# A change to a kernel

A Trainium2 kernel in Tile. Each change is traced through the code before it is run; then its result is given, and at the end why.

## The inputs

From the reference program:

~~~python
D_MODEL = 1024
BATCH = 1
SEQ = 256
DEPTH = 2
CHUNK = 64
N_MIXERS = 2
D_FF = 256 * ((8 * D_MODEL // 3 + 255) // 256)
RMS_EPS = 1e-6
L2_EPS = 1e-6
SC_WIDTH = 3
GDN_HEAD_DIM = 128
GDN_K_HEADS = D_MODEL // 128
GDN_V_HEADS = 2 * GDN_K_HEADS
GDN_KEY_DIM = GDN_K_HEADS * GDN_HEAD_DIM
GDN_VAL_DIM = GDN_V_HEADS * GDN_HEAD_DIM
GDN_CONV_WIDTH = 4
GDN_CONV_DIM = 2 * GDN_KEY_DIM + GDN_VAL_DIM
GDN_IN_DIM = GDN_CONV_DIM + GDN_VAL_DIM + 2 * GDN_V_HEADS
N_SC_LAYERS = (DEPTH + 1) // 2
N_GDN_LAYERS = DEPTH // 2
N_NORMS = 6
kernel_name = "hybrid_shortconv_gdn_macaron_trunk"
_drawn_inputs = setup_inputs
def setup_inputs(seed: int = 0) -> dict:
    key = jax.random.key(seed)
    ks = jax.random.split(key, 16)
    f32 = jnp.float32
    d = D_MODEL
    x = jax.random.normal(ks[0], (BATCH, SEQ, d), f32)
    norm_g = 1.0 + 0.02 * jax.random.normal(ks[1], (DEPTH, N_NORMS, d), f32)
    ffn_w_gate_up = jax.random.normal(ks[2], (DEPTH, 2, d, 2 * D_FF), f32) * d ** -0.5
    ffn_w_down = jax.random.normal(ks[3], (DEPTH, 2, D_FF, d), f32) * D_FF ** -0.5
    sc_w_in = jax.random.normal(ks[4], (N_SC_LAYERS, d, 3 * d), f32) * d ** -0.5
    sc_conv_w = jax.random.normal(ks[5], (N_SC_LAYERS, SC_WIDTH, d), f32) * SC_WIDTH ** -0.5
    sc_w_out = jax.random.normal(ks[6], (N_SC_LAYERS, d, d), f32) * d ** -0.5
    gdn_w_in = jax.random.normal(ks[7], (N_GDN_LAYERS, d, GDN_IN_DIM), f32) * d ** -0.5
    gdn_conv_w = jax.random.normal(ks[8], (N_GDN_LAYERS, GDN_CONV_WIDTH, GDN_CONV_DIM), f32) * GDN_CONV_WIDTH ** -0.5
    gdn_a_log = jnp.log(jax.random.uniform(ks[9], (N_GDN_LAYERS, GDN_V_HEADS), f32, 1.0, 16.0))
    gdn_dt_bias = 1.0 + 0.1 * jax.random.normal(ks[10], (N_GDN_LAYERS, GDN_V_HEADS), f32)
    gdn_norm_w = 1.0 + 0.02 * jax.random.normal(ks[11], (N_GDN_LAYERS, GDN_HEAD_DIM), f32)
    gdn_w_out = jax.random.normal(ks[12], (N_GDN_LAYERS, GDN_VAL_DIM, d), f32) * GDN_VAL_DIM ** -0.5
    return {"x": x, "norm_g": norm_g, "ffn_w_gate_up": ffn_w_gate_up, "ffn_w_down": ffn_w_down,
            "sc_w_in": sc_w_in, "sc_conv_w": sc_conv_w, "sc_w_out": sc_w_out,
            "gdn_w_in": gdn_w_in, "gdn_conv_w": gdn_conv_w, "gdn_a_log": gdn_a_log,
            "gdn_dt_bias": gdn_dt_bias, "gdn_norm_w": gdn_norm_w, "gdn_w_out": gdn_w_out}
def setup_inputs(seed=0):
    import zlib
    import numpy as np
    out = dict(_drawn_inputs(seed))
    spreads = {}
    factors = {'gdn_dt_bias': 57.936, 'gdn_norm_w': 25.236, 'gdn_a_log': 8.0}
    for name, (base, spread) in spreads.items():
        noise = np.random.default_rng([zlib.crc32(name.encode()), seed]).standard_normal(out[name].shape)
        drawn = base * np.exp(spread * noise) if base else spread * noise
        out[name] = __import__('jax').numpy.asarray(drawn.astype(out[name].dtype))
    for name, factor in factors.items():
        out[name] = (out[name] * factor).astype(out[name].dtype)
    return out
~~~

## The kernel

This version passes the check below.

~~~python
from contextlib import ExitStack, nullcontext
import concourse.bass as bass
import concourse.tile as tile
from concourse import mybir
from concourse._compat import with_exitstack
F32 = mybir.dt.float32
F32R = mybir.dt.float32r
AF = mybir.ActivationFunctionType
ALU = mybir.AluOpType
PSUM = bass.MemoryType.PSUM
P = 128
T = 256
NT = 2
D = 1024
KD = D // P
DFF = 2816
NSLAB = DFF // 256
NVH = 16
NG = 4
B32 = 32
EPS = 1e-6
LAG = 6
SPLIT = 1024
HEAD = 2
HEAD0 = 1
NW = 8
NRAW = 3
NSMALL = 22
NBIG = 8
NROW = 3
KQ_WAIT = 3
INV_WAIT = 37
V_WAIT = 4
SCAN_WAIT = 2
ORD = "00111222"
GORD = "00012222"
GSPLIT = 1024
TPOS = 1
DEFER = 4
DEFER0 = 0
ZW1 = 3
ZW2 = 2
SC0 = 3
GUACT = 1
@with_exitstack
def trunk_kernel(ctx: ExitStack, tc: tile.TileContext, x, norm_g, w_gu, w_dn, sc_in, sc_cw, sc_out,
                 gdn_h0, gdn_h1, gdn_a0, gdn_a1, gdn_a2, gdn_v, gdn_z, gdn_cw, gdn_al, gdn_dt, gdn_nw, gdn_out, eye, upper, slower, out, stop=None):
    nc = tc.nc
    V, S, G, PE = nc.vector, nc.scalar, nc.gpsimd, nc.tensor
    const = ctx.enter_context(tc.tile_pool(name="const", bufs=1))
    wp = ctx.enter_context(tc.tile_pool(name="wp", bufs=NW))
    rp = ctx.enter_context(tc.tile_pool(name="rp", bufs=NRAW))
    hp = ctx.enter_context(tc.tile_pool(name="hp", bufs=NSMALL))
    bp = ctx.enter_context(tc.tile_pool(name="bp", bufs=NBIG))
    sp = ctx.enter_context(tc.tile_pool(name="sp", bufs=2))
    ps_acc = ctx.enter_context(tc.tile_pool(name="ps_acc", bufs=4, space=PSUM))
    ps = ctx.enter_context(tc.tile_pool(name="ps", bufs=4, space=PSUM))
    h = [const.tile([P, D], F32, name=f"h{t}") for t in range(NT)]
    for r in (slice(0, 512), slice(512, D)):
        nc.sync.dma_start(h[0][:, r], x[0][:, r])
    ident = const.tile([P, P], F32, name="ident")
    tri_u = const.tile([P, P], F32, name="tri_u")
    tri_s = const.tile([P, P], F32, name="tri_s")
    mhalf = const.tile([P, 8], F32, name="mhalf")
    G.memset(mhalf, -0.5)
    phalf = const.tile([P, 4], F32, name="phalf")
    G.memset(phalf, 0.5)
    def gamma_row(layer, j):
        g = row("gamma")
        nc.sync.dma_start(g, norm_g[layer, j].partition_broadcast(P))
        return g
    class Ticker:
        def __init__(self):
            self.now, self.chains = 0, []
        def start(self, gen, delay=0):
            self.chains.append([self.now + delay, gen])
        def tick(self):
            self.now += 1
            for c in list(self.chains):
                if c[0] <= self.now:
                    try:
                        c[0] = self.now + next(c[1])
                    except StopIteration:
                        self.chains.remove(c)
    tk = Ticker()
    def unit(src, split=SPLIT, after=None):
        n = src.shape[-1]
        raw = rp.tile([P, n], F32, name="raw")
        nc.sync.dma_start(raw, src)
        hi = wp.tile([P, n], F32R, name="whi")
        lo = wp.tile([P, n], F32R, name="wlo")
        for c in range(0, n, split):
            r = slice(c, min(n, c + split))
            with tc.issue_after(after[0]) if after else nullcontext():
                S.activation(hi[:, r], raw[:, r], AF.Copy)
            with tc.issue_after(after[1]) if after else nullcontext():
                V.tensor_tensor(lo[:, r], raw[:, r], hi[:, r], ALU.subtract)
        return hi, lo
    def row(name):
        return sp.tile([P, D], F32, name=name, tag="row", bufs=NROW)
    def slab(shape, dtype, name):
        return hp.tile(shape, dtype, name=name, tag="slab")
    def big(shape, dtype, name):
        return bp.tile(shape, dtype, name=name, tag="big")
    marks = {}
    def load_slab(src, split=SPLIT, order=None):
        us = []
        for q in range(src.shape[0]):
            m = marks[0][int(order[q])] if order else None
            us.append(unit(src[q], 512 if h1[0] and q == 0 else split, m))
            if h1[0] and q == 2:
                nc.sync.dma_start(h[1], x[1])
                h1[0] = False
        return us
    h1 = [True]
    def rstd_of(parts, each=None):
        n = len(parts)
        ss = sp.tile([P, 3], F32, name="ss", bufs=4)
        for i, src in enumerate(parts):
            junk = sp.tile([P, 512], mybir.dt.bfloat16, name="junk", bufs=1)
            sq = S.activation(junk[:, 0:src.shape[-1]], src, AF.Square, scale=1.0 / 32.0, accum_out=ss[:, i:i + 1])
            if each is not None:
                each(i)
        if n == 3:
            G.tensor_scalar(ss[:, 1:2], ss[:, 0:1], ss[:, 1:2], None, ALU.add)
        r = sp.tile([P, 1], F32, name="rstd", bufs=4)
        G.tensor_scalar(r, ss[:, n - 1:n], ss[:, n - 2:n - 1], EPS, ALU.add, ALU.add)
        G.tensor_tensor(r, r, mhalf[:, 0:1], ALU.pow)
        return r, sq.ins
    HALVES = (slice(0, 512), slice(512, D))
    def halves(ap):
        return [ap[:, r] for r in HALVES]
    def pre_norm(t, xh, xl, g):
        r, sq = rstd_of(halves(h[t]))
        xs = row("xs")
        for o, i, gi in zip(halves(xs), halves(h[t]), halves(g)):
            st = V.scalar_tensor_tensor(o, i, r, gi, ALU.mult, ALU.mult).ins
        def turn(after=None):
            for b, o in enumerate(halves(xs)):
                pt = ps.tile([P, 4, P], F32, name="mm")
                with tc.issue_after(after) if after else nullcontext():
                    for k in range(4):
                        PE.transpose(pt[:, k, :], o[:, k * P:(k + 1) * P], ident)
                dh = xh[:, t, 4 * b:4 * b + 4, :]
                a = S.activation(dh, pt, AF.Copy).ins
                v = V.tensor_tensor(xl[:, t, 4 * b:4 * b + 4, :], pt, dh, ALU.subtract).ins
            marks[t] = (None, (sq, st), (a, v))
        return turn
    def post_norm(t, acc, g, dst=None):
        u = row("xs")
        def scale(i):
            a, r = acc[i]
            V.tensor_tensor(u[:, r], a, g[:, r], ALU.mult)
        if dst is None:
            scale(1)
            rstd, sq = rstd_of([a for a, _ in acc])
            scale(0)
        else:
            rstd, sq = rstd_of([a for a, _ in acc], scale)
        for r in HALVES:
            st = V.scalar_tensor_tensor(h[t][:, r], u[:, r], rstd, h[t][:, r], ALU.mult, ALU.add).ins
            if dst is not None:
                nc.sync.dma_start(dst[:, r], h[t][:, r])
        return sq, st
    both = []
    def new_xT():
        x2 = sp.tile([P, 2, NT, KD, P], F32R, name="x2", bufs=1)
        both.append(x2)
        return x2[:, 0], x2[:, 1]
    def act_group(pt, w, t, xh, xl, defer=0):
        per = KD // len(w)
        width = w[0][0].shape[-1] // per
        def part(k):
            c = slice((k % per) * width, (k % per + 1) * width)
            return w[k // per][0][:, c], w[k // per][1][:, c]
        for k in range(KD + defer):
            if k < KD:
                hi, lo = part(k)
                PE.matmul(pt, lhsT=xh[:, t, k, :], rhs=hi, start=(k == 0), stop=False)
                PE.matmul(pt, lhsT=xh[:, t, k, :], rhs=lo, start=False, stop=False)
            if k >= defer:
                j = k - defer
                PE.matmul(pt, lhsT=xl[:, t, j, :], rhs=part(j)[0], start=False, stop=(j == KD - 1))
                if j % 2:
                    tk.tick()
    def head_slabs(ws, xh, xl, evac, mid, defer=DEFER):
        late = None
        for t in range(NT):
            if t == 1:
                mid()
            for i, w in enumerate(ws):
                n = w[0][0].shape[-1] * len(w) // KD
                pt = ps.tile([P, n], F32, name="mm")
                act_group(pt, w, t, xh, xl, 0 if i else defer)
                if late is not None:
                    late()
                late = evac(t, i, pt)
        return late
    def stat_group(ptile, w, col, xh, xl):
        per = KD // len(w)
        width = w[0][0].shape[-1] // per
        for k in range(KD):
            c = (k % per) * width + col
            hi = w[k // per][0][:, c:c + P]
            lo = w[k // per][1][:, c:c + P]
            PE.matmul(ptile, lhsT=hi, rhs=xh[:, :, k, :], start=(k == 0), stop=False)
            PE.matmul(ptile, lhsT=hi, rhs=xl[:, :, k, :], start=False, stop=False)
            PE.matmul(ptile, lhsT=lo, rhs=xh[:, :, k, :], start=False, stop=(k == KD - 1))
            if k % 4 == 3:
                tk.tick()
    def wide_group(w, col):
        pt = ps.tile([P, 2, T], F32, name="mm")
        xx = both[-1]
        per = KD // len(w)
        width = w[0][0].shape[-1] // per
        for k in range(KD):
            c = (k % per) * width + col
            hi = w[k // per][0][:, c:c + P]
            lo = w[k // per][1][:, c:c + P]
            PE.matmul(pt, lhsT=hi, rhs=xx[:, :, :, k, :], start=(k == 0), stop=False)
            PE.matmul(pt[:, 1, :], lhsT=lo, rhs=xx[:, 0, :, k, :], start=False, stop=(k == KD - 1))
            if k % 4 == 3:
                tk.tick()
        return pt
    def total(pt, dst):
        c = sp.tile([P, T], F32, name="corr")
        S.activation(c, pt[:, 1, :], AF.Copy)
        V.tensor_tensor(dst, pt[:, 0, :], c, ALU.add)
    def out_proj(srcs, yh, yl, finish, last, lag=LAG):
        n = len(srcs)
        acc = [[(ps_acc.tile([P, 512], F32, name="acc"), r) for r in HALVES] for _ in range(NT)]
        if last:
            b = ps.tile([P, 512], F32, name="mm")
            acc[1][1:] = [(acc[1][1][0][:, 0:256], slice(512, 768)), (b[:, 0:256], slice(768, D))]
        ws = {}
        def step(t, c, parts=None):
            hi, lo = ws[c]
            for o, r in parts or acc[t]:
                PE.matmul(o, lhsT=yh(c, t), rhs=hi[:, r], start=(c == 0), stop=False)
                PE.matmul(o, lhsT=yh(c, t), rhs=lo[:, r], start=False, stop=False)
                i = PE.matmul(o, lhsT=yl(c, t), rhs=hi[:, r], start=False, stop=(c == n - 1)).ins
            tk.tick()
            return i
        turn = None
        for c in range(n + lag):
            if c < n:
                ws[c] = unit(srcs[c])
                step(0, c)
                if c == n - 1:
                    turn = finish(0, acc[0])
            if c >= lag and not (last and c >= n):
                i = step(1, c - lag)
                if c == n + lag - 1 - TPOS and turn:
                    turn(i)
        if last:
            for part in acc[1]:
                for c in range(n - lag, n):
                    step(1, c, [part])
        def mid():
            turn = finish(1, acc[1])
            if turn:
                turn()
        return mid
    def ffn_proj(layer, ab, xh, xl, mid, head=HEAD):
        src = w_gu[layer, ab]
        hh, hl = [None] * NSLAB, [None] * NSLAB
        def alloc(s):
            if s < NBIG:
                b = big([P, 2, 2, T], F32R, "hb")
                hh[s], hl[s] = b[:, 0], b[:, 1]
            else:
                hh[s] = slab([P, 2, T], F32R, "hh")
                hl[s] = slab([P, 2, T], F32R, "hl")
        for s in range(head):
            alloc(s)
        def evac_head(t, s, pt):
            sg = sp.tile([P, 256], F32, name="sg")
            S.activation(sg, pt[:, 0:256], AF.Silu)
            hf = sp.tile([P, 256], F32, name="hf")
            V.tensor_tensor(hf, sg, pt[:, 256:512], ALU.mult)
            def late():
                tp = ps.tile([P, 2, P], F32, name="mm")
                for j in range(2):
                    PE.transpose(tp[:, j, :], hf[:, j * P:(j + 1) * P], ident)
                dh = hh[s][:, :, t * P:(t + 1) * P]
                S.activation(dh, tp, AF.Copy)
                V.tensor_tensor(hl[s][:, :, t * P:(t + 1) * P], tp, dh, ALU.subtract)
            return late
        late = head_slabs([load_slab(src[s], SPLIT, (ORD if layer + ab else "0222")[4 * s:]) for s in range(head)], xh, xl, evac_head, mid,
                          DEFER if layer + ab else DEFER0)
        for s in range(head, NSLAB):
            alloc(s)
            w = load_slab(src[s])
            for j in range(2):
                pg = wide_group(w, j * P)
                pu = wide_group(w, 256 + j * P)
                if late is not None:
                    late()
                    late = None
                sg = sp.tile([P, T], F32, name="sg")
                total(pg, sg)
                S.activation(sg, sg, AF.Silu)
                hf = sp.tile([P, T], F32, name="hf")
                total(pu, hf)
                V.tensor_tensor(hf, sg, hf, ALU.mult)
                S.activation(hh[s][:, j, :], hf, AF.Copy)
                V.tensor_tensor(hl[s][:, j, :], hf, hh[s][:, j, :], ALU.subtract)
        return slab_view(hh), slab_view(hl)
    def slab_view(hs):
        return lambda c, t: hs[c // 2][:, c % 2, t * P:(t + 1) * P]
    def sc_proj(xh, xl, mid):
        hh, hl, cv = [], [], []
        cw = const.tile([P, KD, 3], F32, name="cw")
        nc.sync.dma_start(cw, sc_cw)
        for s in range(4):
            cv.append(slab([P, 2, T], F32, "cv"))
        def evac_head(t, s, pt):
            sg = sp.tile([P, 256], F32, name="sg")
            S.activation(sg, pt[:, 0:256], AF.Copy)
            hf = sp.tile([P, 256], F32, name="hf")
            V.tensor_tensor(hf, sg, pt[:, 256:512], ALU.mult)
            def late():
                tp = ps.tile([P, 2, P], F32, name="mm")
                for j in range(2):
                    PE.transpose(tp[:, j, :], hf[:, j * P:(j + 1) * P], ident)
                S.activation(cv[s][:, :, t * P:(t + 1) * P], tp, AF.Copy)
            return late
        y = []
        late = head_slabs([load_slab(sc_in[s], SPLIT, ORD[4 * s:]) for s in range(HEAD)], xh, xl, evac_head, mid)
        def conv(s):
            yc = slab([P, 2, T], F32, "yc")
            for j in range(2):
                ch = 2 * s + j
                V.tensor_scalar(yc[:, j, :], cv[s][:, j, :], cw[:, ch, 2:3], None, ALU.mult)
                for k in (1, 2):
                    V.scalar_tensor_tensor(yc[:, j, k:], cv[s][:, j, 0:T - k], cw[:, ch, 2 - k:3 - k],
                                           yc[:, j, k:], ALU.mult, ALU.add)
            y.append(yc)
        for s in range(4):
            if s >= HEAD:
                w = load_slab(sc_in[s])
                for j in range(2):
                    pc = wide_group(w, j * P)
                    pv = wide_group(w, 256 + j * P)
                    sg = sp.tile([P, T], F32, name="sg")
                    total(pc, sg)
                    hf = sp.tile([P, T], F32, name="hf")
                    total(pv, hf)
                    V.tensor_tensor(cv[s][:, j, :], sg, hf, ALU.mult)
                    if late is not None:
                        late()
                        late = None
                        for i in range(HEAD):
                            conv(i)
                conv(s)
        for s in range(2):
            w = load_slab(sc_in[4 + s])
            for i in range(2):
                ab = big([P, 2, 2, T], F32R, "hb")
                a, b = ab[:, 0], ab[:, 1]
                hh.append(a)
                hl.append(b)
                hf = sp.tile([P, 2, T], F32, name="yb")
                for j in range(2):
                    total(wide_group(w, (2 * i + j) * P), hf[:, j, :])
                V.tensor_tensor(hf, y[2 * s + i], hf, ALU.mult)
                S.activation(a, hf, AF.Copy)
                V.tensor_tensor(b, hf, a, ALU.subtract)
        return slab_view(hh), slab_view(hl)
    def gdn_proj(xh, xl, mid):
        nc.sync.dma_start(tri_u, upper)
        nc.sync.dma_start(tri_s, slower)
        cw = const.tile([P, 32, 4], F32, name="gcw")
        nc.sync.dma_start(cw, gdn_cw)
        nw = const.tile([P, 1], F32, name="gnw")
        nc.sync.dma_start(nw, gdn_nw)
        al = const.tile([P, NVH], F32, name="al")
        nc.sync.dma_start(al, gdn_al.partition_broadcast(P))
        dtb = const.tile([P, NVH], F32, name="dtb")
        nc.sync.dma_start(dtb, gdn_dt.partition_broadcast(P))
        def small(name, n=2 * NVH):
            return const.tile([P, n], F32, name=name)
        ba = small("ba", 4 * NVH).rearrange("p (t n) -> p t n", t=NT)
        beta = small("beta").rearrange("p (t n) -> p t n", t=NT)
        g = small("glog").rearrange("p (t n) -> p t n", t=NT)
        dec = [[None] * NG for _ in range(NT)]
        etail = small("etail", NVH)
        eg = small("eg", NVH)
        def bc(ap, n):
            return ap.unsqueeze(1).broadcast_to([P, n, ap.shape[-1]])
        def side_bank():
            return (ps if tail[0] else ps_acc).tile([P, 4, P], F32, name="mm" if tail[0] else "acc")
        tail = [False]
        def gates():
            def sm(name):
                return sp.tile([P, NT, NVH], F32, name=name, bufs=1)
            a, u, e, z, q = sm("ga"), sm("gb"), sm("gc"), sm("gd"), sm("ge")
            G.tensor_tensor(a, ba[:, :, NVH:], bc(dtb, NT), ALU.add)
            G.tensor_scalar(u, a, 0.0, -2.0, ALU.max, ALU.mult)
            G.tensor_tensor(e, a, u, ALU.add)
            S.activation(e, e, AF.Exp)
            S.activation(al, al, AF.Exp)
            S.activation(beta, ba[:, :, 0:NVH], AF.Exp, scale=-1.0)
            V.tensor_scalar(z, e, 2.0, None, ALU.add)
            V.reciprocal(z, z)
            V.tensor_tensor(z, z, e, ALU.mult)
            V.tensor_tensor(u, z, z, ALU.mult)
            V.tensor_scalar(q, u, 1.0 / 19.0, None, ALU.mult)
            for k in (17, 15, 13, 11, 9, 7, 5, 3):
                V.scalar_tensor_tensor(q, q, 1.0 / k, u, ALU.add, ALU.mult)
            V.scalar_tensor_tensor(q, q, 1.0, z, ALU.add, ALU.mult)
            V.tensor_scalar(a, a, 0.0, None, ALU.max)
            V.scalar_tensor_tensor(q, q, 2.0, a, ALU.mult, ALU.add)
            V.scalar_tensor_tensor(g, q, -1.0, bc(al, NT), ALU.mult, ALU.mult)
            G.tensor_scalar(beta, beta, 1.0, None, ALU.add)
            V.reciprocal(beta, beta)
            pg = side_bank().rearrange("p a b -> p (a b)")[:, 0:2 * NVH].rearrange("p (t n) -> p t n", t=NT)
            PE.matmul(pg[:, 0, :], lhsT=tri_s, rhs=g[:, 0, :], start=True, stop=True)
            PE.matmul(pg[:, 1, :], lhsT=tri_u, rhs=g[:, 1, :], start=True, stop=True)
            S.activation(etail, pg[:, 0, :], AF.Exp)
            S.activation(eg, pg[:, 1, :], AF.Exp)
        def decays():
            gus = []
            for gi in range(NG):
                gu = big([P, NT, 4, P], F32, "gu")
                for t in range(NT):
                    if 2 * gi + t < GUACT:
                        for hv in range(4):
                            S.activation(gu[:, t, hv, :], tri_u, AF.Copy, scale=g[:, t, 4 * gi + hv:4 * gi + hv + 1])
                        continue
                    V.tensor_tensor(gu[:, t], bc(tri_u, 4),
                                    g[:, t, 4 * gi:4 * gi + 4].unsqueeze(2).broadcast_to([P, 4, P]), ALU.mult)
                gus.append(gu)
            while not convs:
                yield 1
            for gi in range(NG):
                for t in range(NT):
                    pd = side_bank()
                    PE.matmul(pd, lhsT=tri_s, rhs=gus[gi][:, t], start=True, stop=True)
                    d = slab([P, 4, P], F32, "dec")
                    last_exp[0] = S.activation(d, pd, AF.Exp).ins
                    G.affine_select(d, d, pattern=[[0, 4], [1, P]], compare_op=ALU.is_ge, fill=0.0, base=0,
                                    channel_multiplier=-1)
                    dec[t][gi] = d
                if gi % 2:
                    yield 1
            dec_done[0] = True
            while convs:
                kq_silu(*convs.pop(0))
        dec_done, convs = [False], []
        last_exp = [None]
        def silu(o, i):
            with tc.issue_after(last_exp[0]):
                S.activation(o, i, AF.Silu)
        kq = [None] * KD
        kq1 = [None] * KD
        ktok = const.tile([P, KD, P], F32, name="ktok")
        KQ = [[None] * NT for _ in range(NG)]
        Dsc, nk, eq, wt = [None] * NG, [None] * NG, [None] * NG, [None] * NG
        Ld = row("blk").rearrange("p (a b) -> p a b", a=B32)
        def conv(dst, src, ch):
            S.activation(dst, src, AF.Copy, scale=cw[:, ch, 3:4])
            for j in (1, 2, 3):
                V.scalar_tensor_tensor(dst[:, j:], src[:, 0:T - j], cw[:, ch, 3 - j:4 - j],
                                       dst[:, j:], ALU.mult, ALU.add)
        raws, kq_time = {}, [0] * KD
        def kq_raw(kh, c, src):
            if kh not in raws:
                raws[kh] = slab([P, 2, T], F32, "kq")
            conv(raws[kh][:, c, :], src, c * KD + kh)
            if c == 1:
                if dec_done[0]:
                    kq_silu(kh, raws[kh])
                else:
                    convs.append((kh, raws[kh]))
        def kq_silu(kh, t_):
            silu(t_, t_)
            kq[kh], kq_time[kh] = t_, tk.now
        def kq_chain():
            for gi in range(NG):
                ss = sp.tile([P, NT, 2, 2], F32, name="kss", bufs=2)
                k1 = slab([P, 2, 2, P], F32, "kq1")
                pkq = []
                for i in range(2):
                    kh = 2 * gi + i
                    while kq[kh] is None or tk.now < kq_time[kh] + KQ_WAIT:
                        yield 1
                    tp = side_bank().rearrange("p (t c) d -> p t c d", t=NT)
                    for t in range(NT):
                        for c in range(2):
                            PE.transpose(tp[:, t, c, :], kq[kh][:, c, t * P:(t + 1) * P], ident)
                    pk = side_bank().rearrange("p (t c) d -> p t c d", t=NT)
                    for t in range(NT):
                        PE.matmul(pk[:, t, :, :], lhsT=kq[kh][:, 0, t * P:(t + 1) * P],
                                  rhs=kq[kh][:, :, t * P:(t + 1) * P], start=True, stop=True)
                    pkq.append(pk)
                    S.activation(ktok[:, kh, :], tp[:, 0, 0, :], AF.Copy)
                    S.activation(k1[:, i, :, :], kq[kh][:, :, P:], AF.Copy)
                    kq1[kh] = k1[:, i, :, :]
                    for t in range(NT):
                        for c in range(2):
                            junk = sp.tile([P, 512], mybir.dt.bfloat16, name="junk", bufs=1)
                            S.activation(junk[:, 0:P], tp[:, t, c, :], AF.Square, accum_out=ss[:, t, c, i:i + 1])
                    yield 1
                while dec[1][gi] is None:
                    yield 1
                G.tensor_scalar(ss, ss, EPS, None, ALU.add)
                rk = sp.tile([P, NT, 2], F32, name="rk", bufs=2)
                V.reciprocal(rk, ss[:, :, 0, :])
                dd = small(f"dsc{gi}", 8).rearrange("p (t n) -> p t n", t=NT)
                for t in range(NT):
                    G.tensor_tensor(dd[:, t, :].rearrange("p (k v) -> p k v", k=2),
                                    beta[:, t, 4 * gi:4 * gi + 4].rearrange("p (k v) -> p k v", k=2),
                                    rk[:, t, :].unsqueeze(2).broadcast_to([P, 2, 2]), ALU.mult)
                for t in range(NT):
                    m = big([P, 4, 2, P], F32, "KQ")
                    for hv in range(4):
                        V.scalar_tensor_tensor(m[:, hv, :, :], pkq[hv // 2][:, t, :, :], dd[:, t, hv:hv + 1],
                                               bc(dec[t][gi][:, hv, :], 2), ALU.mult, ALU.mult)
                    KQ[gi][t] = m
                    for b in range(4):
                        r = slice(b * B32, (b + 1) * B32)
                        o = Ld[r, :, 8 * gi + t:8 * gi + t + 7:2].rearrange("p i v -> p v i")
                        i_ = m[r, :, 0, b * B32:(b + 1) * B32]
                        S.activation(o, i_, AF.Copy)
                n = small(f"nk{gi}", 4).rearrange("p (t n) -> p t n", t=NT)
                G.tensor_tensor(n, ss[:, :, 0, :], phalf.rearrange("p (t n) -> p t n", t=NT), ALU.pow)
                q = small(f"eq{gi}", 4).rearrange("p (t n) -> p t n", t=NT)
                G.tensor_scalar(q, ss[:, :, 1, :], 128.0 * EPS, None, ALU.mult)
                w = small(f"wt{gi}", 4)
                G.tensor_tensor(w, etail[:, 4 * gi:4 * gi + 4], dd[:, 0, :], ALU.mult)
                Dsc[gi], nk[gi], eq[gi], wt[gi] = dd, n, q, w
                yield 1
            tk.start(invert())
        inv_done = [False] * NG
        def invert():
            LL = row("blk").rearrange("p (a b) -> p a b", a=B32)
            V.transpose(LL, Ld)
            X = row("blk").rearrange("p (a b) -> p a b", a=B32)
            G.memset(X, 0.0)
            G.memset(X.rearrange("p i c -> p (i c)")[:, 0:B32 * B32:B32 + 1], 1.0)
            for j in range(B32 - 1):
                n, m = B32 - 1 - j, j + 1
                tmp = sp.tile([P, 256], F32, name="sg")
                tv = tmp[:, 0:n * m].rearrange("p (i c) -> p i c", i=n)
                V.tensor_tensor(tv, LL[:, j + 1:, j:j + 1].broadcast_to([P, n, m]),
                                X[:, j:j + 1, 0:m].broadcast_to([P, n, m]), ALU.mult)
                V.tensor_tensor(X[:, j + 1:, 0:m], X[:, j + 1:, 0:m], tv, ALU.subtract)
            Xd = row("blk").rearrange("p (a b) -> p a b", a=B32)
            V.transpose(Xd.rearrange("p h c -> p c h"), X.rearrange("p i c -> p c i"))
            Yd = row("blk").rearrange("p (a b) -> p a b", a=B32)
            V.transpose(Yd.rearrange("p h i -> p i h"), X)
            T1 = row("blk").rearrange("p (a b) -> p a b", a=B32)
            for gi in range(NG):
                for t in range(NT):
                    for b in range(4):
                        r = slice(b * B32, (b + 1) * B32)
                        G.tensor_copy(KQ[gi][t][r, :, 0, r], Yd[r, 8 * gi + t:8 * gi + t + 7:2, :])
            yield INV_WAIT
            for half in range(2):
                hs = slice(16 * half, 16 * half + 16)
                gis = (2 * half, 2 * half + 1)
                E = {}
                for gi in gis:
                    E[gi] = slab([P, 8, 64], F32, "E64")
                    for b in range(2):
                        r = slice(b * B32, (b + 1) * B32)
                        G.tensor_copy(E[gi][r, :, r], Xd[r, 8 * gi:8 * gi + 8, :])
                    G.memset(E[gi][0:B32, :, B32:], 0.0)
                pt = side_bank().rearrange("p a (b c) -> p (a b) c", c=B32)
                for x in range(16):
                    ht = 16 * half + x
                    m = KQ[ht // 8][ht % 2]
                    for b in (0, 2):
                        r0, r1 = slice(b * B32, (b + 1) * B32), slice((b + 1) * B32, (b + 2) * B32)
                        PE.matmul(pt[r1, x, :], lhsT=m[r0, (ht // 2) % 4, 0, r1], rhs=Xd[r0, ht, :],
                                  start=True, stop=True)
                for b in (1, 3):
                    r = slice(b * B32, (b + 1) * B32)
                    S.activation(T1[r, hs, :], pt[r], AF.Copy)
                yield 1
                py = side_bank().rearrange("p a (b c) -> p (a b) c", c=B32)
                for x in range(16):
                    ht = 16 * half + x
                    for b in (0, 2):
                        r0, r1 = slice(b * B32, (b + 1) * B32), slice((b + 1) * B32, (b + 2) * B32)
                        PE.matmul(py[r0, x, :], lhsT=T1[r1, ht, :], rhs=Yd[r1, ht, :], start=True, stop=True)
                    PE.matmul(py[B32:64, x, :], lhsT=Yd[B32:64, ht, :], rhs=T1[B32:64, ht, :], start=True, stop=True)
                for gi in gis:
                    x0 = 8 * (gi % 2)
                    S.activation(E[gi][B32:64, :, 0:B32], py[B32:64, x0:x0 + 8, :], AF.Copy, scale=-1.0)
                    for t in range(NT):
                        for b in (0, 2):
                            r0, r1 = slice(b * B32, (b + 1) * B32), slice((b + 1) * B32, (b + 2) * B32)
                            S.activation(KQ[gi][t][r0, :, 0, r1], py[r0, x0 + t:x0 + t + 7:2, :], AF.Copy, scale=-1.0)
                yield 1
                lo, up = slice(0, 64), slice(64, P)
                for gi in gis:
                    pz = side_bank().rearrange("p a (b c) -> p (a b) c", c=64)
                    for x in range(8):
                        PE.matmul(pz[up, x, :], lhsT=KQ[gi][x % 2][lo, x // 2, 0, up], rhs=E[gi][lo, x, :],
                                  start=True, stop=True)
                    S.activation(E[gi][up], pz[up], AF.Copy)
                yield 1
                for gi in gis:
                    pw = side_bank().rearrange("p a (b c) -> p (a b) c", c=64)
                    for x in range(8):
                        PE.matmul(pw[lo, x, :], lhsT=E[gi][up, x, :], rhs=KQ[gi][x % 2][up, x // 2, 0, up],
                                  start=True, stop=True)
                    for t in range(NT):
                        S.activation(KQ[gi][t][lo, :, 0, up], pw[lo, t:t + 7:2, :], AF.Copy, scale=-1.0)
                    inv_done[gi] = True
        nv = [None] * NG
        def v_pair(gi, i, pt, tiles):
            vc = sp.tile([P, 2, T], F32, name="yb")
            for j in range(2):
                conv(vc[:, j, :], pt[:, j, :], 16 + 4 * gi + 2 * i + j)
            silu(vc, vc)
            yield V_WAIT
            tp = ps.tile([P, NT, 2, P], F32, name="mm")
            for t in range(NT):
                for j in range(2):
                    PE.transpose(tp[:, t, j, :], vc[:, j, t * P:(t + 1) * P], ident)
            for t in range(NT):
                S.activation(tiles[t][:, 2 * i:2 * i + 2, :], tp[:, t, :, :], AF.Copy,
                             scale=nk[gi][:, t, i:i + 1])
            if i == 1:
                nv[gi] = tiles
        oS = [[None] * NG for _ in range(NT)]
        osc = [[None] * NG for _ in range(NT)]
        def solve(gi, t, r):
            pu = side_bank()
            for hv in range(4):
                PE.matmul(pu[:, hv, :], lhsT=KQ[gi][t][:, hv, 0, :], rhs=r[:, hv, :], start=True, stop=True)
            y = slab([P, 4, P], F32, "ysol")
            S.activation(y, pu, AF.Copy)
            yield SCAN_WAIT
            return y
        def intra(gi, t, y):
            po = side_bank()
            for hv in range(4):
                PE.matmul(po[:, hv, :], lhsT=KQ[gi][t][:, hv, 1, :], rhs=y[:, hv, :],
                          start=True, stop=True)
            return po
        def out_scale(gi, t, o):
            ss = sp.tile([P, 4], F32, name="oss", bufs=2)
            for hv in range(4):
                junk = sp.tile([P, 512], mybir.dt.bfloat16, name="junk", bufs=1)
                S.activation(junk[:, 0:P], o[:, hv, :], AF.Square, accum_out=ss[:, hv:hv + 1])
            r = small(f"osc{gi}_{t}", 4)
            G.tensor_scalar(ss, ss, 1.0 / 128.0, None, ALU.mult)
            G.tensor_tensor(r.rearrange("p (k v) -> p k v", k=2), ss.rearrange("p (k v) -> p k v", k=2),
                            eq[gi][:, t, :].unsqueeze(2).broadcast_to([P, 2, 2]), ALU.add)
            G.tensor_tensor(r, r, mhalf[:, 0:4], ALU.pow)
            osc[t][gi] = r
            oS[t][gi] = o
        def scan(gi):
            while nv[gi] is None or not inv_done[gi]:
                yield 1
            yield SC0
            y = yield from solve(gi, 0, nv[gi][0])
            yw = row("yw")[:, 0:4 * P].rearrange("p (a b) -> p a b", a=4)
            for hv in range(4):
                V.tensor_scalar(yw[:, hv, :], y[:, hv, :], wt[gi][:, hv:hv + 1], None, ALU.mult)
            po = intra(gi, 0, y)
            o = slab([P, 4, P], F32, "oS")
            S.activation(o, po, AF.Copy)
            yield SCAN_WAIT
            pS = side_bank()
            for i in range(2):
                PE.matmul(pS[:, 2 * i:2 * i + 2, :], lhsT=ktok[:, 2 * gi + i, :], rhs=yw[:, 2 * i:2 * i + 2, :],
                          start=True, stop=True)
            St = row("St")[:, 0:4 * P].rearrange("p (a b) -> p a b", a=4)
            S.activation(St, pS, AF.Copy)
            out_scale(gi, 0, o)
            yield SCAN_WAIT
            pp, pq = side_bank(), side_bank()
            for c, dst in ((0, pp), (1, pq)):
                for i in range(2):
                    PE.matmul(dst[:, 2 * i:2 * i + 2, :], lhsT=kq1[2 * gi + i][:, c, :],
                              rhs=St[:, 2 * i:2 * i + 2, :], start=True, stop=True)
            r = row("rsol")[:, 0:4 * P].rearrange("p (a b) -> p a b", a=4)
            o = slab([P, 4, P], F32, "oS")
            for hv in range(4):
                c = slice(4 * gi + hv, 4 * gi + hv + 1)
                V.scalar_tensor_tensor(r[:, hv, :], pp[:, hv, :], eg[:, c], nv[gi][1][:, hv, :],
                                       ALU.mult, ALU.subtract)
            for hv in range(4):
                c = slice(4 * gi + hv, 4 * gi + hv + 1)
                S.activation(o[:, hv, :], pq[:, hv, :], AF.Copy, scale=eg[:, c])
            yield SCAN_WAIT
            y = yield from solve(gi, 1, r)
            po = intra(gi, 1, y)
            V.tensor_tensor(o, o, po, ALU.subtract)
            out_scale(gi, 1, o)
        hh = [[None] * NG for _ in range(NT)]
        hl = [[None] * NG for _ in range(NT)]
        def z_chain(gi, t, zs):
            while osc[t][gi] is None:
                yield 1
            yield ZW1
            for hv in range(4):
                V.scalar_tensor_tensor(zs[:, hv, :], oS[t][gi][:, hv, :], osc[t][gi][:, hv:hv + 1], zs[:, hv, :],
                                       ALU.mult, ALU.mult)
            yield ZW2
            tp = ps.tile([P, 4, P], F32, name="mm")
            for hv in range(4):
                PE.transpose(tp[:, hv, :], zs[:, hv, :], ident)
            ab = big([P, 2, 4, P], F32R, "hb")
            a, b = ab[:, 0], ab[:, 1]
            S.activation(a, tp, AF.Copy, scale=nw)
            V.scalar_tensor_tensor(b, tp, nw, a, ALU.mult, ALU.subtract)
            hh[t][gi], hl[t][gi] = a, b
        def z_group(gi):
            w = load_slab(gdn_z[gi])
            for t in range(NT):
                pt = ps.tile([P, 512], F32, name="mm")
                act_group(pt, w, t, xh, xl)
                zs = slab([P, 4, P], F32, "zs")
                silu(zs, pt.rearrange("p (h d) -> p h d", h=4))
                tk.start(z_chain(gi, t, zs))
        craw = [slab([P, 2, T], F32, "craw") for _ in range(4)]
        order = [(kh, c) for kh in range(KD) for c in range(2)]
        heads = [order[0:3], order[3:7]]
        def evac_head(t, s, pt):
            n = len(heads[s])
            if s == 0:
                S.activation(ba[:, t, :], pt[:, 0:2 * NVH], AF.Copy)
                pt = pt[:, 2 * NVH:]
                if t == 1:
                    gates()
                    tk.start(decays())
            tok = sp.tile([P, 4, P], F32, name="yb")
            S.activation(tok[:, 0:n, :], pt.rearrange("p (h d) -> p h d", h=n), AF.Copy)
            def late():
                tp = ps.tile([P, 4, P], F32, name="mm")
                for i in range(n):
                    PE.transpose(tp[:, i, :], tok[:, i, :], ident)
                for i, (kh, c) in enumerate(heads[s]):
                    S.activation(craw[kh][:, c, t * P:(t + 1) * P], tp[:, i, :], AF.Copy)
            return late
        def head_tail(late):
            yield 1
            late()
            for kh, c in order[0:7]:
                kq_raw(kh, c, craw[kh][:, c, :])
        tk.start(head_tail(head_slabs([load_slab(gdn_h0, GSPLIT, GORD), load_slab(gdn_h1, GSPLIT, GORD[4:])], xh, xl, evac_head, mid, 0)))
        tk.start(kq_chain())
        pt = None
        for src, tiles in ((gdn_a0, order[7:11]), (gdn_a1, order[11:15]), (gdn_a2, order[15:16])):
            w = load_slab(src)
            for i, (kh, c) in enumerate(tiles):
                if i % 2 == 0:
                    pt = ps.tile([P, 2, T], F32, name="mm")
                stat_group(pt[:, i % 2, :], w, i * P, xh, xl)
                kq_raw(kh, c, pt[:, i % 2, :])
        def v_group(gi):
            w = load_slab(gdn_v[gi])
            tiles = [slab([P, 4, P], F32, "nv") for _ in range(NT)]
            tk.start(scan(gi))
            for i in range(2):
                pt = ps.tile([P, 2, T], F32, name="mm")
                for j in range(2):
                    stat_group(pt[:, j, :], w, (2 * i + j) * P, xh, xl)
                tk.start(v_pair(gi, i, pt, tiles))
        for gi in range(NG - 1):
            z_group(gi)
        for gi in range(NG):
            v_group(gi)
        z_group(NG - 1)
        tail[0] = True
        def view(hs):
            def get(c, t):
                while hs[t][c // 4] is None:
                    tk.tick()
                return hs[t][c // 4][:, c % 4, :]
            return get
        return view(hh), view(hl)
    seq = []
    for layer in range(2):
        seq += [(layer, 0, 'ffn', 0), (layer, 2, 'mix', None), (layer, 4, 'ffn', 1)]
    seq = seq[:stop]
    xT = new_xT()
    g0 = gamma_row(0, 0)
    nc.sync.dma_start(ident, eye)
    pre_norm(0, *xT, g0)()
    mid = lambda xT=xT: pre_norm(1, *xT, g0)()
    for i, (layer, jn, kind, ab) in enumerate(seq):
        last = i == len(seq) - 1
        xh, xl = xT
        if kind == 'ffn':
            hh, hl = ffn_proj(layer, ab, xh, xl, mid, HEAD if i else HEAD0)
            src = [w_dn[layer, ab, c] for c in range(DFF // P)]
        else:
            if layer == 0:
                hh, hl = sc_proj(xh, xl, mid)
                src = [sc_out[c] for c in range(KD)]
            else:
                hh, hl = gdn_proj(xh, xl, mid)
                src = [gdn_out[c] for c in range(NVH)]
        gpost = gamma_row(layer, jn + 1)
        if kind == 'ffn':
            G.tensor_scalar(gpost, gpost, 0.5, None, ALU.mult)
        gpre = None
        if not last:
            gpre = gamma_row(seq[i + 1][0], seq[i + 1][1])
            xT = new_xT()
        def finish(t, acc, last=last, xT=xT, gpost=gpost, gpre=gpre):
            post_norm(t, acc, gpost, out[t] if last else None)
            return None if last else pre_norm(t, *xT, gpre)
        mid = out_proj(src, hh, hl, finish, last)
    mid()
def layout(x, norm_g, ffn_w_gate_up, ffn_w_down, sc_w_in, sc_conv_w, sc_w_out,
           gdn_w_in, gdn_conv_w, gdn_a_log, gdn_dt_bias, gdn_norm_w, gdn_w_out):
    import numpy as np
    def slabs(w, groups, width):
        w = np.asarray(w)
        n = w.shape[1] // (groups * width)
        w = w.reshape(4, 2, P, groups, n, width).transpose(4, 0, 2, 1, 3, 5)
        return np.ascontiguousarray(w.reshape(n, 4, P, 2 * groups * width))
    def cols(parts, n):
        w = np.concatenate(parts, axis=1)
        return c(w.reshape(n, KD // n, P, w.shape[1]).transpose(0, 2, 1, 3).reshape(n, P, -1))
    def c(a):
        return np.ascontiguousarray(a)
    gu = np.asarray(ffn_w_gate_up)
    dn = np.asarray(ffn_w_down)
    sc = np.asarray(sc_w_in)[0]
    gw = np.asarray(gdn_w_in)[0]
    ba = gw[:, 6 * D:]
    kqt = np.stack([gw[:, D:2 * D].reshape(D, KD, P), gw[:, :D].reshape(D, KD, P)], axis=2).reshape(D, 2 * D)
    gcw = np.asarray(gdn_conv_w)[0]
    gcw = np.concatenate([gcw[:, D:2 * D], gcw[:, :D], gcw[:, 2 * D:]], axis=1)
    return {
        "x": c(np.asarray(x).reshape(NT, P, D)),
        "norm_g": c(norm_g),
        "w_gu": c([[slabs(gu[i, j], 2, 256) for j in range(2)] for i in range(2)]),
        "w_dn": c(dn.reshape(2, 2, DFF // P, P, D)),
        "sc_in": c(np.concatenate([slabs(sc[:, D:], 2, 256), slabs(sc[:, :D], 1, 512)])),
        "sc_cw": c(np.asarray(sc_conv_w)[0].reshape(3, KD, P).transpose(2, 1, 0)),
        "sc_out": c(np.asarray(sc_w_out)[0].reshape(KD, P, D)),
        "gdn_h0": cols([ba, kqt[:, 0:3 * P]], 4),
        "gdn_h1": cols([kqt[:, 3 * P:7 * P]], 4),
        "gdn_a0": cols([kqt[:, 7 * P:11 * P]], 4),
        "gdn_a1": cols([kqt[:, 11 * P:15 * P]], 4),
        "gdn_a2": cols([kqt[:, 15 * P:]], 1),
        "gdn_v": slabs(gw[:, 2 * D:4 * D], 1, 512),
        "gdn_z": slabs(gw[:, 4 * D:6 * D], 1, 512),
        "gdn_cw": c(gcw.reshape(4, 32, P).transpose(2, 1, 0)),
        "gdn_al": c(np.asarray(gdn_a_log)[0]),
        "gdn_dt": c(np.asarray(gdn_dt_bias)[0]),
        "gdn_nw": c(np.asarray(gdn_norm_w)[0].reshape(P, 1)),
        "gdn_out": c(np.asarray(gdn_w_out)[0].reshape(NVH, P, D)),
        "eye": np.eye(P, dtype=np.float32),
        "upper": np.triu(np.ones((P, P), np.float32)),
        "slower": np.tril(np.ones((P, P), np.float32), -1),
    }
def kernel(**inputs):
    import concourse.bacc as bacc
    from concourse.bass_utils import run_bass_kernel_spmd
    arrays = layout(**inputs)
    nc = bacc.Bacc("TRN2", target_bir_lowering=False, num_devices=1)
    args = [nc.dram_tensor(f"in_{n}", a.shape, mybir.dt.from_np(a.dtype), kind="ExternalInput").ap()
            for n, a in arrays.items()]
    args.append(nc.dram_tensor("out", (NT, P, D), F32, kind="ExternalOutput").ap())
    with tile.TileContext(nc) as tc:
        trunk_kernel(tc, *args)
    r = run_bass_kernel_spmd(nc, [{f"in_{n}": a for n, a in arrays.items()}], core_ids=[0])
    return r.results[0]["out"].reshape(1, T, D)
~~~

## The check

Each version is built for the chip and then run in the instruction-level simulator with its race detector on. The run must end, and the outputs must be finite and agree with the reference within bounds. A version can fail by a data race, a semaphore race, a deadlock, NaN or inf, wrong values, a read of memory that it has not written, or a refusal by the build. The simulator fills memory that was never written with NaN and refuses most reads of bytes that still belong to an earlier tile. Tile gives a tile its slot at its first write; tiles of one tag take their slots in the order in which the code first writes them, while other ready work may be reordered; a deadlock over slots is found when the kernel is built.

## Change 1, to the kernel above

~~~diff
--- before.py
+++ after.py
@@ -29,7 +29,7 @@
 NBIG = 8
 NROW = 3
 KQ_WAIT = 3
-INV_WAIT = 37
+INV_WAIT = 4
 V_WAIT = 4
 SCAN_WAIT = 2
 ORD = "00111222"
@@ -414,6 +414,7 @@
             V.scalar_tensor_tensor(g, q, -1.0, bc(al, NT), ALU.mult, ALU.mult)
             G.tensor_scalar(beta, beta, 1.0, None, ALU.add)
             V.reciprocal(beta, beta)
+        def gate_sums():
             pg = side_bank().rearrange("p a b -> p (a b)")[:, 0:2 * NVH].rearrange("p (t n) -> p t n", t=NT)
             PE.matmul(pg[:, 0, :], lhsT=tri_s, rhs=g[:, 0, :], start=True, stop=True)
             PE.matmul(pg[:, 1, :], lhsT=tri_u, rhs=g[:, 1, :], start=True, stop=True)
@@ -433,6 +434,7 @@
                 gus.append(gu)
             while not convs:
                 yield 1
+            gate_sums()
             for gi in range(NG):
                 for t in range(NT):
                     pd = side_bank()
@@ -546,6 +548,7 @@
                 V.tensor_tensor(tv, LL[:, j + 1:, j:j + 1].broadcast_to([P, n, m]),
                                 X[:, j:j + 1, 0:m].broadcast_to([P, n, m]), ALU.mult)
                 V.tensor_tensor(X[:, j + 1:, 0:m], X[:, j + 1:, 0:m], tv, ALU.subtract)
+                yield 1
             Xd = row("blk").rearrange("p (a b) -> p a b", a=B32)
             V.transpose(Xd.rearrange("p h c -> p c h"), X.rearrange("p i c -> p c i"))
             Yd = row("blk").rearrange("p (a b) -> p a b", a=B32)
~~~

### Trace

1. Hunks in order.
 - `INV_WAIT` goes from 37 to 4, the wait before the block-merge half of `invert()`.
 - The tail of `gates()` (bank `pg`, two matmuls, the `etail` and `eg` exponentials) becomes `gate_sums()`.
 - `decays()` calls `gate_sums()` after `while not convs`, before its `pd` banks.
 - The 31-trip loop over X gains `yield 1`. It touches `row` tiles LL and X and the `sg` tag (bufs 2).

2. Scope of `gate_sums`. It uses `g`, `tri_s`, `tri_u`, `etail`, `eg` and `side_bank`, all names of `gdn_proj` or of the enclosing `trunk_kernel`. None is a local of `gates()`, whose local tiles are a, u, e, z, q. In `evac_head`, `gates()` precedes `tk.start(decays())`, so `g` is written by `scalar_tensor_tensor(g, q, -1.0, ...)` before the sums read it. Closed.

3. Does anything read `etail` or `eg` before the later write? `etail` is read in `kq_chain` by `G.tensor_tensor(w, etail[...], dd...)`, behind `while dec[1][gi] is None`. `dec[1][gi]` is set inside `decays()` after `gate_sums()`. `eg` is read only in `scan`, which waits for `inv_done`, and `invert` starts after `kq_chain` ends. Closed by the `dec` wait.

4. Bank for `pg`. `tail[0]` is False, so it is an `acc` tile of 4 slots. `mid()` of the earlier projection ran at t == 1, before `evac_head(1, 0)`, so those accumulators have all their readers emitted. `pg` is released by the two exponentials, emitted before the first `pd`. The two matmuls each use `start=True, stop=True` on disjoint columns of one bank. The Trainium skill's PSUM page says a second `first_mm` clears only bits, not data, and neither group accumulates further. Closed.

5. Could `decays` hang on `convs`? `head_tail` yields once, calls `late()`, and `kq_raw` with c = 1 appends while `dec_done` is False. Those lines are untouched and `gate_sums` has no yield, so tick counts stay. `last_exp[0]` is still set before `kq_silu`.

6. Loop timing. Let `invert` first run at tick T. Before: all 31 trips at T, resume at T+37. After: j=0 at T, j=15 at T+15, j=30 at T+30, then Xd, Yd and the KQ copies at T+31, and with 4 more the merge at T+35. The merge is two ticks earlier.

7. Arithmetic under interleaving. Trip j=0: n=31, m=1, temporary 31 elements. Trip j=15: n=16, m=16, 256 elements, exactly the tile. Trip j=30: n=1, m=31. Each trip reads row j of X, completed by earlier trips. Generator locals survive a yield, and X, LL are named nowhere else.

8. Tag `sg` across yields: its other users are `ffn_proj` and `sc_proj`, not active during these ticks. Each temporary is read in its own trip before the yield.

9. Tag `row`, 3 slots. Writes go Ld, LL, X, then Xd (Ld dead after LL), Yd (LL dead after the loop), T1 (X dead after Yd). Could another `row` tile be written first between T and T+31? `yw`, `St` and `rsol` come from `scan`, gated by `inv_done`; gamma rows come after `gdn_proj` returns. After the last a-slab there are 24 + 32 + 8 = 64 ticks. `kq_chain` ends some 5 ticks in, so T is about 6 and the merge ends near 47. Closed.

10. Scan against the second half. `inv_done[0]` falls at T+38 and the last Yd/T1 reads at T+39. A scan adds `SC0` = 3 and `SCAN_WAIT` = 2, so `yw` comes at T+43 or later. Within a scan `pS` reads `yw` before `St`, and `pp`, `pq` read `St` before `rsol`, so each row frees its predecessor.

11. Slab slots near tick 41: kq1 4, zs 6, nv up to 6, E64 2, total 18 of 22. The second E64 pair comes after the first pair's last read. Two `ysol` near 47 make about 20. `nv` for group 3 arrives when the first `nv` tiles are being consumed. Earlier scans release them sooner, not later.

12. Big slots: 4 `gu` tiles have their readers in `decays` before the KQ tiles that wait for `dec`; each `hb` follows `osc[t][gi]`, when `KQ[gi][t]` has been read. Eight suffice.

13. KQ contents: the Yd copies move to T+31, but their first readers, the `pt` matmuls, are emitted at T+35. Ld was taken from the same blocks in `kq_chain` earlier. Program order keeps write before read, and the tracked dependencies carry it. Vector work for slabs and `v_pair` falls between trips without needing X.

14. Weighing. No fault was found. The riskiest access is the live X and LL rows held over 31 ticks in a 3-slot tag; `while nv[gi] is None or not inv_done[gi]` keeps every competing row out. The remaining doubt is slot pressure from the two-tick shift. The forecast is a pass.

Verdict before the run: it passes the check (chance of passing: 94 in 100).

### Result

The version passed the check.

## Why change 1 passed

A near version deadlocked:

~~~text
DeadlockException: Deadlock detected!
Tile E64_8400 (needed by I-8401, InstTensorCopy from kernel.py::571) is waiting for a slot of tag 'slab' of pool 'hp' (bufs=22); all of that tag's slots are held by E64_8256, E64_8260, kq1_6513, kq1_6783, kq1_6910, kq1_7198, nv_7372, nv_7373, nv_7568, nv_7569, nv_7750, nv_7751, nv_7932, nv_7933, zs_6618, zs_6666, zs_6995, zs_7022, zs_7283, zs_7310, zs_8168, zs_8239.
Tile gamma_8243 (needed by I-8244, InstDMACopy from kernel.py::70) is waiting for a slot of tag 'row' of pool 'sp' (bufs=3); all of that tag's slots are held by blk_8177, blk_8179, gamma_8241.
[cut]
~~~

From that version to this one:

~~~diff
--- before.py
+++ after.py
@@ -750,6 +750,6 @@
         tk.start(head_tail(head_slabs([load_slab(gdn_h0, GSPLIT, GORD), load_slab(gdn_h1, GSPLIT, GORD[4:])], xh, xl, evac_head, mid, 0)))
         tk.start(kq_chain())
-        for z, (src, tiles) in enumerate(((gdn_a0, order[7:11]), (gdn_a1, order[11:15]), (gdn_a2, order[15:16]))):
-            z_group(z)
+        pt = None
+        for src, tiles in ((gdn_a0, order[7:11]), (gdn_a1, order[11:15]), (gdn_a2, order[15:16])):
             w = load_slab(src)
             for i, (kh, c) in enumerate(tiles):
@@ -767,4 +767,6 @@
                     stat_group(pt[:, j, :], w, (2 * i + j) * P, xh, xl)
                 tk.start(v_pair(gi, i, pt, tiles))
+        for gi in range(NG - 1):
+            z_group(gi)
         for gi in range(NG):
             v_group(gi)
~~~

The fragile place is tag `row` with `NROW = 3`. Xd and Yd stay live until T1 has been written and read in the merge, so T1 must get its first write before the gamma rows that follow `gdn_proj`.

The order `for gi in range(NG - 1): z_group(gi)` after the a-slabs ensures this. It leaves 24 + 32 + 8 = 64 ticks after the last a-slab. `invert` starts about tick 6, so with 31 trips and `INV_WAIT = 4` T1 is written near 41 and the merge ends near 47.

The near version ran one of those z groups before each a-slab, leaving 32 + 8 = 40 ticks after the last a-slab. Its message shows `blk_8177` and `blk_8179` (likely Xd and Yd) plus `gamma_8241` filling the tag while `gamma_8243` waits. T1 stands behind that gamma, and the held rows need T1 to be released. `E64_8400` waiting behind eight `nv` and eight `zs` tiles is the other visible end of the jam.

The deciding rule is the stated first-write order within a tag, with the code's tick counts. The near version yielded no program, so nothing of it reached a chip.

The trace in hindsight. The forecast was right. Step 9 decided it: three `row` slots, 64 ticks available, merge ended near 47; all recount correctly, as do T+35 in step 6 and T+39 in step 10.

Step 14 is false in saying the `while nv[gi] is None or not inv_done[gi]` line "keeps every competing row out". It gates only scan rows; the gamma rows have no such gate and are kept back only by the remaining ticks, as step 9 itself had counted.

Step 13 is false in naming the `pt` matmuls as the first readers of the Yd copies. Those copies write the diagonal blocks `KQ[gi][t][r, :, 0, r]`, while the `pt` matmuls read the off-diagonal blocks `m[r0, ..., 0, r1]`; the first matmuls to read copied blocks are the `pw` ones, whose `rhs` is `KQ[gi][x % 2][up, x // 2, 0, up]`, at T+38. They still come after the copies, so the conclusion holds.

Step 11's "about 20" slab slots was an estimate, not a full count. The pass settles the doubt about slot pressure for this order.

To carry over. When a generator holding tiles of a small tag is spread over ticks, or groups that supply ticks are moved, count the ticks left before the next ungated tile of that tag and compare them with the generator's last new tile.
